# A change to a kernel

A Trainium2 kernel in raw Bass. Each change is traced through the code before it is run; then its result is given, and at the end why.

## The inputs

From the reference program:

~~~python
D_MODEL = 2048
BATCH = 1
SEQ = 256
DEPTH = 1
HG_HEADS = 8
HG_KDIM = 128
HG_VDIM = 128
HG_QF = HG_HEADS * HG_KDIM
HG_WIDTH = HG_HEADS * HG_VDIM
HG_CHUNK = 64
AT_HEADS = 16
AT_KV_HEADS = 2
AT_HEAD_DIM = 64
AT_GROUP = AT_HEADS // AT_KV_HEADS
AT_WIDTH = AT_HEADS * AT_HEAD_DIM
AT_KV_WIDTH = AT_KV_HEADS * AT_HEAD_DIM
WINDOW = 128
BLOCK = 128
D_FF = 4 * D_MODEL
EPS = 1e-6
SPLIT_SIZES = (HG_QF, HG_QF, HG_WIDTH, HG_WIDTH, AT_WIDTH, AT_KV_WIDTH, AT_KV_WIDTH, D_MODEL, D_MODEL)
D_IN = sum(SPLIT_SIZES)
N_DIFF_HEADS = 8
DIFF_QK_DIM = 64
DIFF_V_DIM = 2 * DIFF_QK_DIM
N_DSA_HEADS = 8
DSA_HEAD_DIM = 128
N_IDX_HEADS = 16
IDX_DIM = 64
INDEX_TOPK = 256
D_FF_2 = ((8 * D_MODEL // 3 + 255) // 256) * 256
ROPE_THETA = 500000.0
ROPE_FRACTION = 4
Q_BLOCK = 128
ADA_CHUNKS = 6
RMS_EPS = 1e-6
DIFF_Q = N_DIFF_HEADS * 2 * DIFF_QK_DIM
DIFF_K = N_DIFF_HEADS * 2 * DIFF_QK_DIM
DIFF_V = N_DIFF_HEADS * DIFF_V_DIM
DSA_Q = N_DSA_HEADS * DSA_HEAD_DIM
IDX_K = IDX_DIM
def setup_inputs(seed=0):
    out = dict(first_inputs(seed))
    for name, value in second_inputs(seed + 1).items():
        if name != "x":
            out[name + "_2"] = value
    return out
def setup_inputs(seed=0):
    import zlib
    import numpy as np
    out = dict(_drawn_inputs(seed))
    spreads = {}
    factors = {'q_norm': 3.48,
     'k_norm': 3.366,
     'sinks': 6.792,
     'g_attn_pre_2': 3.259,
     'g_attn_post_2': 4.676,
     'g_ffn_pre_2': 3.479,
     'g_ffn_post_2': 4.841,
     'lambda_q1_2': 64.0,
     'lambda_k1_2': 200.0,
     'lambda_q2_2': 4.103,
     'g_diff_sub_2': 5.543}
    for name, (base, spread) in spreads.items():
        noise = np.random.default_rng([zlib.crc32(name.encode()), seed]).standard_normal(out[name].shape)
        drawn = base * np.exp(spread * noise) if base else spread * noise
        out[name] = __import__('jax').numpy.asarray(drawn.astype(out[name].dtype))
    for name, factor in factors.items():
        out[name] = (out[name] * factor).astype(out[name].dtype)
    return out
~~~

## The kernel

This version passes the check below. Parts that the changes do not touch are left out, as marked.

~~~python
from contextlib import ExitStack
import numpy as np
import concourse.bass as bass
from concourse import mybir
F32 = mybir.dt.float32
F32R = mybir.dt.float32r
I32 = mybir.dt.int32
ACT = mybir.ActivationFunctionType
ALU = mybir.AluOpType
AX = mybir.AxisListType
P = 128
T = 256
D = 2048
ND = D // P
EPS = 1e-6
NEG = -1e30
TAKEN = -3e38
TOPK = 64
SC = 3 * P
QT = (slice(0, P), slice(P, SC))
# ... lines 21 to 23 left out
C_NMIX, C_NFFN, C_GAPRE, C_GAPOST, C_GFPRE, C_GFPOST, C_C, C_LB, C_HG, C_GD, C_QN, C_KN = (
# ... lines 25 to 29 left out
    def __init__(self, before, steps, wide=None):
        self.panel = before.panel + sum(before.steps) if before else 0
# ... lines 32 to 44 left out
LF2 = Layer(L8B, ([4] * 12) * 2 + [4] * 6 + [3] * 4, wide=0)
# ... lines 46 to 74 left out
def build(nc, x, norm_mix, w_in, lb_logits, hg_norm, q_norm, k_norm, sinks, w_hg_out, w_at_out,
# ... lines 76 to 84 left out
    with ctx:
# ... lines 86 to 91 left out
        hs = at("hs", [P, ND, 2 * T], F32R, 64)
# ... lines 93 to 103 left out
        ts = at("ts", [P, 4, T], F32, 176)
        x_rows = at("x_rows", [P, 2, D], F32, 156)
        a_rows = at("a_rows", [P, 2, D], F32, 96)
        x_back = at("x_back", [P, 2, D], F32, 96)
        mix_rows = at("mix_rows", [P, 2, D], F32, 124)
        f_rows = at("f_rows", [P, 2, D], F32, 124)
        ff_rows = at("ff_rows", [P, 2, D], F32, 156)
        ga_row = at("ga_row", [P, D], F32, 148)
# ... lines 112 to 130 left out
        mod = at("mod", [P, 96], F32, 204.5)
# ... lines 132 to 141 left out
        eps = sm_cols[:, 32:33]
# ... lines 143 to 151 left out
        a1 = sm_cols[:, 64:80]
        ga = sm_cols[:, 80:96]
        a2 = sm_cols[:, 96:112]
# ... lines 155 to 162 left out
        row_sq = [sm_cols[:, 128 + 8 * i:136 + 8 * i] for i in range(5)]
        row_sum = [sm_cols[:, 168 + 2 * i:170 + 2 * i] for i in range(5)]
        row_root = [sm_cols[:, 178 + 2 * i:180 + 2 * i] for i in range(5)]
# ... lines 166 to 195 left out
        ps = ctx.enter_context(nc.psum_tensor("ps", [P, 8, 512], F32))
        sems = {}
        def sem(name):
            if name not in sems:
                sems[name] = ctx.enter_context(nc.semaphore(name))
            return sems[name]
# ... lines 202 to 205 left out
        across_done, across_copied, across_summed = sem("across_done"), sem("across_copied"), sem("across_summed")
# ... lines 207 to 216 left out
        def _(sp):
# ... lines 218 to 337 left out
        R_OUT, R_A, R_MIXED, R_F, R_FF = range(5)
        FILL_MIX, FILL_MIXED, FILL_FFN, FILL_A, FILL_ATT, FILL_F = range(6)
# ... lines 340 to 372 left out
        def _(pe):
# ... lines 374 to 397 left out
            def first_half():
                pe.wait_ge(tile_summed, 4)
                pe.wait_ge(sem("hs_lo"), 2)
# ... lines 401 to 411 left out
            def across(p, panels, b, lhs, split=None, after={}, apart=0, done=across_done):
# ... lines 413 to 417 left out
                def tokens(h, i):
# ... lines 419 to 447 left out
            def factors_across():
                pe.wait_ge(sem("row_diagonal"), 4)
                pe.wait_ge(sem("hs_lo"), ND * FILL_FFN + 12)
# ... lines 451 to 454 left out
            def out_turn(q):
                pe.wait_ge(across_summed, 2 * q + 2)
                for i in range(2):
# ... lines 458 to 460 left out
                            mm = nc.tensor.transpose(ps[:, (4, 6, 0, 2)[q] + i, a * T + t * P:a * T + (t + 1) * P],
                                                     x_rows[:, t, k * P:(k + 1) * P], ident[:])
                    mm.then_inc(sem("rows_turned"), 1)
# ... lines 464 to 470 stand in the diff
                        mm = nc.tensor.transpose(ps[:, b, a * T + i * P:a * T + (i + 1) * P],
                                                 src[:, i, (2 * j + a) * P:(2 * j + a + 1) * P], ident[:])
                    if i:
                        mm.then_inc(sem("rows_turned"), 1)
# ... lines 475 to 482 left out
            def pair_sums(ns, b, part=None):
                for n in part or ns:
                    _, kind, row, _ = pair_norms[n]
# ... lines 486 to 503 left out
            def first_turn(j):
                pe.wait_ge(x_loaded[j // 2], 16)
                if j >= 4:
                    pe.wait_ge(sem("hs_lo"), 2 * (j - 4) + 2)
# ... lines 508 to 520 left out
            def vectors_turn():
                pe.wait_ge(vectors_loaded, 16 * N_VECTORS)
                pe.wait_ge(sem("hs_lo"), 10)
# ... lines 524 to 538 left out
            nc.tensor.transpose(ps[:, 3, 0:ND], rows2[0:ND, :], ident[0:ND, 0:ND]).then_inc(sem("vectors_turned"), 1)
# ... lines 540 to 542 left out
            step(0, 0, 0, 0, FULL, from_hs, split=(sem("hs_lo"), 0), done=1,
                 after=dict([(h, first_turn_after(2 + h)) for h in range(1, 5)] + [(5, last_turns)]))
            pe.wait_ge(sem("hs_lo"), ND)
# ... lines 546 to 638 left out
            def swa_mix(u):
# ... lines 640 to 643 left out
                for part in range(3):
                    for j, m in enumerate(heads):
                        dst = ps[half(m), 6, (0, P, P)[part]:(P, T, T)[part]]
# ... lines 647 to 708 left out
                    pe.wait_ge(sem("hs_lo"), ND * FILL_MIXED + 4 * q - 4)
# ... lines 710 to 718 left out
                    pe.wait_ge(sem("hs_lo"), ND * FILL_MIXED + (12, 16)[d // 2])
                across(L4.panel + 4 * d, 4, (4, 6, 0, 2)[d], mixed_part,
                       split=(sem("hs_lo"), ND * FILL_MIXED) if d == 0 else None,
# ... lines 722 to 728 left out
                        pe.wait_ge(sem("hs_lo"), ND * FILL_FFN + 8)
# ... lines 730 to 732 left out
                         split=(sem("hs_lo"), ND * FILL_FFN) if (c, s) == (0, 0) else None,
# ... lines 734 to 848 left out
            step(L7.panel, 0, L7.step, 0, FULL, from_hs, split=(sem("hs_lo"), ND * FILL_A),
                 after={h: turn_after(0, 3 + h) for h in range(5)})
# ... lines 851 to 888 left out
            pe.wait_ge(sem("hs_lo"), ND * FILL_ATT + 8)
# ... lines 890 to 896 left out
            for s in range(4):
# ... lines 898 to 901 left out
                across(L8B.panel + 2 * s, 2, 2 * s, diff_part,
                       split=(sem("hs_lo"), ND * FILL_ATT + 8) if s == 0 else None, apart=4 if s == 3 else 0)
            rows_turns(1)
            ff2_lo = sem("ff2_lo")
            def hidden_turn(c, g, u):
# ... lines 907 to 909 left out
                elif c == 2 and u == 0:
                    pe.wait_ge(across_summed, 54)
# ... lines 912 to 920 left out
            for c in range(3):
                up = LF2.panel + 48 * c
                steps, panels = (8, 4) if c < 2 else (6, 3)
                for s in range(steps):
# ... lines 925 to 927 left out
                    if s < 2:
                        if c == 0:
                            pe.wait_ge(across_summed, 42 + 2 * s)
                        elif c == 1:
                            pe.wait_ge(across_copied, 10 + 2 * s)
                        else:
                            pe.wait_ge(across_summed, 50 + 2 * s)
# ... lines 935 to 937 left out
                    across(up + 4 * s, 4, 2 * (g % 2), normed_part,
                           split=(sem("hs_lo"), ND * FILL_F) if g == 0 else None, after=after, done=sem("gate_done"))
# ... lines 940 to 949 left out
        def _(pool):
# ... lines 951 to 954 left out
        def _(act):
            def feed(h, dp):
                if h >= N_HALVES:
                    return
                slot, q = (h // 2) % RAW_SLOTS, h % 2
                if h == 0:
                    act.wait_ge(sem("first_loaded"), 16)
                elif q == 0 or h == 1:
                    act.wait_ge(raw_loaded[slot], PANEL_INC * (h // 8 + 1) + PANEL_INC // 4 * dp)
                act.wait_ge(half_used, h + 2 * dp + 1)
                nc.scalar.activation(wh[:, h % WH_SLOTS, :], raw[:, slot, HALF * q:HALF * (q + 1)], ACT.Copy
                                     ).then_inc(wh_ready, 1)
                at_half = h + 2 * dp - 4
                if at_half == 2 * LG.panel + 50:
                    act.wait_ge(sem("swa_out_lo"), 8)
                for n in ADA_LOADED.get(at_half, []):
                    ada_load(n)
                if at_half in ADA_OUT:
                    m = ADA_OUT[at_half]
                    act.wait_ge(ada_folded, m + 2)
                    act.dma_start(ada_spill[m], ada_part[:].rearrange("p i j -> p (i j)")).then_inc(ada_spilled, 16)
                if at_half in ADA_BACK:
                    m = ADA_BACK[at_half]
                    act.wait_ge(ada_spilled, 16 * (m + 1))
                    if m:
                        act.wait_ge(ada_read, m)
                    quarters = ada_spill[m].rearrange("(r c) (i j) -> c r i j", r=4, i=4)
                    for i in range(4):
                        act.dma_start(ada_quarters[32 * i:32 * i + 32, :, :], quarters[:, :, i, :]
                                      ).then_inc(ada_back, 16)
# ... lines 985 to 989 left out
            def copy_halves(t, dt, p_end, dp, widths=(P, P, P, P)):
                last = len(widths) - 1
                for n, m in enumerate(widths):
# ... lines 993 to 997 left out
                    nc.scalar.activation(te[0:m, n, :], ps[0:m, bank(t, n), T:2 * T], ACT.Copy
                                         ).then_inc(half_copied, 1 if n < 3 and n < last else 4 - n)
            def row_square(q, i, x, d, r, ready, n, junk=unused):
                act.wait_ge(ready, n)
                if q >= 2:
                    act.wait_ge(sem("row_squared"), q - 1)
                nc.scalar.activation(junk[:, q % 2, :], x[:, r, 512 * d:512 * d + 512], ACT.Square,
                                     accum_out=row_sq[i][:, 4 * r + d:4 * r + d + 1]).then_inc(sem("row_squared"), 1)
# ... lines 1006 to 1016 stand in the diff
                    nc.scalar.activation(hs[:, k, 0:T], ps[:, (4, 5, 6, 7, 0, 1, 2, 3)[k // 2], k % 2 * T:k % 2 * T + T],
                                         ACT.Copy, scale=cols[:, C_NFFN + k:C_NFFN + k + 1]
                                         ).then_inc(sem("hs_hi"), 1)
            def last_steps():
                for d in range(4):
                    p = L4.panel + 4 * d
                    for h in range(8):
                        feed(2 * p + h + 4, 0)
                        if (d, h) == (0, 3):
                            mixed_high(3)
                        if d and h == 1:
                            row_squares(R_OUT, x_rows, d - 1, across_summed, 2 * d - 2, junk=unused_out)
# ... lines 1029 to 1037 stand in the diff
                        act.wait_ge(across_done, a + 1)
                    else:
                        act.wait_ge(half_used, 2 * p_end + 4)
                    nc.scalar.activation(dst[:, r, 512 * d:512 * d + 512], ps[:, b + r, :], ACT.Copy
# ... lines 1042 to 1049 left out
            def pair_roots(ns, b):
# ... lines 1051 to 1053 left out
                nc.scalar.activation(rstd[0:64, 1, :], ps[0:64, b, 0:T], ACT.Sqrt, bias=eps[0:64, :],
                                     scale=1.0 / 64).then_inc(sem("set_rooted"), 1)
# ... lines 1056 to 1060 left out
            nc.scalar.activation(cols[:, 0:ND], ps[:, 3, 0:ND], ACT.Copy).then_inc(sem("cols_ready"), 1)
            def x_square(t):
# ... lines 1063 to 1066 left out
                if t:
                    act.wait_ge(sem("x_squared"), 2)
                    nc.scalar.activation(x_root, x_sum, ACT.Sqrt, bias=eps, scale=1.0 / D).then_inc(sem("x_rooted"), 1)
            def first_high(j):
                act.wait_ge(sem("xn_turned"), j + 1)
                for a in range(2):
                    k = 2 * j + a
                    nc.scalar.activation(hs[:, k, 0:T], ps[:, 4 + j % 4, a * T:(a + 1) * T], ACT.Copy,
                                         scale=cols[:, C_NMIX + k:C_NMIX + k + 1]).then_inc(sem("hs_hi"), 1)
# ... lines 1076 to 1081 left out
            def setup_funcs():
                act.wait_ge(sem("setup_values"), 1)
                nc.scalar.activation(csil, cols[:, C_C:C_C + ND], ACT.Silu).then_inc(sem("setup_funcs"), 1)
# ... lines 1085 to 1093 left out
            for s in range(2):
                for h in range(8):
# ... lines 1096 to 1100 left out
                    if (s, h) == (0, 6):
# ... lines 1102 to 1104 left out
                        nc.scalar.activation(bada, ps[:, 4, 0:96], ACT.Copy).then_inc(sem("cols_ready"), 1)
# ... lines 1106 to 1109 left out
                    if (s, h) == (1, 5):
                        act.wait_ge(sem("norm_summed"), 1)
                        nc.scalar.activation(rstd[:, 0, :], ps[:, 0, 0:T], ACT.Copy).then_inc(sem("rooted"), 1)
# ... lines 1113 to 1122 left out
            def hg_values(d):
                for i in range(2):
# ... lines 1125 to 1128 left out
                    nc.scalar.activation(z[:, Z_HI + 4 * d:Z_HI + 4 * d + 4, i * P:(i + 1) * P],
                                         ps[:, 4 * d + i, :].rearrange("p (h c) -> p h c", h=4), ACT.Copy,
                                         scale=x_root[:, i:i + 1]).then_inc(sem("v_ready"), 1)
# ... lines 1132 to 1136 left out
            def hg_exps(lo, n, shifted):
                b = slice(lo % 4, lo % 4 + n)
                act.wait_ge(sem("hg_shifted"), shifted)
                nc.scalar.activation(eb[:, b, :], ea[:, b, :], ACT.Exp, scale=-1.0).then_inc(sem("hg_exp"), 1)
# ... lines 1141 to 1211 left out
            def heads_of_first(n):
# ... lines 1213 to 1229 left out
                if n == 28:
                    for h in range(8):
                        act.wait_ge(sem("hg_gated"), h // 2 + 1)
                        nc.scalar.activation(ohg[:, h, 0:T], z[:, Z_HI + h, :], ACT.Copy).then_inc(sem("ohg_hi"), 1)
# ... lines 1234 to 1266 left out
            def mixed_high(q):
                for k in range(4 * q, 4 * q + 4):
                    act.wait_ge(sem("mixed_turned"), k // 2 + 1)
                    nc.scalar.activation(hs[:, k, 0:T], ps[:, (4, 0)[q % 2] + k % 4 // 2, k % 2 * T:k % 2 * T + T], ACT.Copy
                                         ).then_inc(sem("hs_hi"), 1)
# ... lines 1272 to 1288 left out
            def hidden(c):
                for s in range(4):
# ... lines 1291 to 1304 left out
                    for n in range(4):
                        act.wait_ge(sem("ff_value"), 16 * c + 4 * s + n + 1)
                        nc.scalar.activation(ff[:, 4 * s + n, 0:T], ts[:, n, :], ACT.Copy
                                             ).then_inc(sem("ff_hi"), 1)
            spill_v = xt_spill.rearrange("p (r d) -> p r d", r=2)
            def x_spill(d):
                act.wait_ge(across_summed, 32 + 2 * d + 2)
                act.dma_start(spill_v[:, :, 512 * d:512 * d + 512], x_rows[:, :, 512 * d:512 * d + 512]
                              ).then_inc(sem("xt_spilled"), 16)
            def down(c):
                for d in range(4):
                    p = LF1.panel + 16 + 4 * d
# ... lines 1317 to 1326 stand in the diff
                        feed(2 * p + h + 4, 32 * c)
                        if c == 3 and d and h == 1:
                            row_squares(R_A, x_rows, d - 1, across_summed, 30 + 2 * d)
# ... lines 1330 to 1377 left out
            def diff_pt(u):
# ... lines 1379 to 1382 left out
                nc.scalar.activation(pt1[:, u % 2, :], ps[:, 6, 0:3 * P], ACT.Copy).then_inc(DIFF["pt_ready"], 1)
            def diff_high(u):
                act.wait_ge(DIFF["mixed"], u + 1)
                nc.scalar.activation(z[:, Z_DV + u, :], ps[:, 7, 0:T], ACT.Copy).then_inc(DIFF["out_hi"], 1)
            def attention_high(tiles):
                for j in tiles:
                    src = z[:, (Z_SQ if j < 8 else Z_DV - 8) + j, :]
                    nc.scalar.activation(hs[:, j, 0:T], src, ACT.Copy).then_inc(sem("hs_hi"), 1)
            def heads_of_second(n):
                if n == 25:
# ... lines 1393 to 1396 left out
                    nc.scalar.activation(iw, ps[:, 6, 2 * P:2 * P + 32].rearrange("p (a c) -> p a c", a=2), ACT.Copy,
                                         scale=1.0 / 32).then_inc(sem("v_ready"), 1)
# ... lines 1399 to 1410 left out
                if n == 88:
                    act.wait_ge(sem("row_spilled"), 16)
                    act.wait_ge(sem("hs_lo"), ND * FILL_ATT + 8)
                    act.dma_start(ga_row[:], row_spill[0:1, :].to_broadcast([P, D])).then_inc(sem("row_loaded"), 16)
# ... lines 1415 to 1427 left out
                if n == 90:
                    act.wait_ge(sem("spread_in"), 48)
                    nc.scalar.activation(spread[:], spread_in2[:], ACT.Copy).then_inc(sem("spread_loaded"), 1)
# ... lines 1431 to 1440 left out
                if n == 98:
                    act.wait_ge(DIFF["turned"], 8)
                    act.dma_start(x_back[:], spill_v).then_inc(sem("xt_reloaded"), 16)
# ... lines 1444 to 1486 left out
            for s in range(4):
# ... lines 1488 to 1493 left out
                rows_out(40 + s, p + 2, 2 * (s % 2), mix_rows, s)
            for s in range(4):
                p = L8B.panel + 2 * s
                for h in range(4 if s < 3 else 0):
                    feed(2 * p + h + 4, 0)
                    if s and h == 1:
                        row_squares(R_MIXED, mix_rows, s - 1, across_summed, 38 + 2 * s)
# ... lines 1501 to 1517 stand in the diff
            hs_high(1, 2)
            feed(2 * LF2.panel + 3, 0)
            def hidden_high(g, u):
                act.wait_ge(sem("ff2_turned"), g + 1)
                nc.scalar.activation(ff[:, u:u + 2, 0:T], ps[:, 4 + g % 2, :].rearrange("p (a t) -> p a t", a=2), ACT.Copy
# ... lines 1523 to 1539 left out
            for c in range(2):
                for s in range(8):
                    gated(LF2.panel + 48 * c + 4 * s, 8 * c + s, 2 * s)
                for d in range(4):
                    p = LF2.panel + 48 * c + 32 + 4 * d
                    for h in range(8):
# ... lines 1546 to 1552 left out
                        if (c, d, h) == (1, 3, 0):
                            act.wait_ge(sem("row_spilled"), 32)
                            act.dma_start(gf_row[:], row_spill[1:2, :].to_broadcast([P, D])
                                          ).then_inc(sem("row_loaded"), 16)
                    if c == 0:
                        rows_out(48 + d, p + 4, 2 * d, ff_rows, d)
            for s in range(6):
                gated(LF2.panel + 96 + 4 * s, 16 + s, 2 * s)
            for d in range(4):
                p = LF2.panel + 120 + 3 * d
                for h in range(6):
                    feed(2 * p + h + 4, 0)
                    if (d, h) == (0, 2):
                        hidden_high(21, 10)
                        nc.scalar.activation(m8[:, 0, 0:1], eps, ACT.Sqrt)
# ... lines 1568 to 1576 stand in the diff
                              ).then_inc(sem("out_stored"), 16)
        @block.vector
        def _(dve):
            chain = [0]
            def link(ins):
                chain[0] += 1
                ins.then_inc(sem("dve_chain"), 1)
                dve.wait_ge(sem("dve_chain"), chain[0])
                return ins
            def feed(h, dp):
                if h >= N_HALVES:
                    return
                slot, q = (h // 2) % RAW_SLOTS, h % 2
                dve.wait_ge(wh_ready, h + 2 * dp + 1)
                nc.vector.tensor_tensor(wl[:, h % WH_SLOTS, :], raw[:, slot, HALF * q:HALF * (q + 1)],
                                        wh[:, h % WH_SLOTS, :], ALU.subtract).then_inc(wl_ready, 1)
                at_half = h + 2 * dp - 4
                if at_half in ADA_FOLDED:
                    ada_fold(ADA_FOLDED[at_half])
                if at_half in ADA_CLOSED:
                    ada_close(ADA_CLOSED[at_half])
                if at_half in ADA_ADDED:
                    ada_add(ADA_ADDED[at_half] // 16, ADA_ADDED[at_half] % 16)
            def ada_add(chunk, k):
                dve.wait_ge(ada_loaded[k % 4], 64 * chunk + 16 * (k // 4 + 1))
                if k == 0:
                    dve.wait_ge(ada_folded, chunk + 1)
                    ins = nc.vector.tensor_scalar(ada_acc[:], ada_ring[0], csil[:, 0:1], None, ALU.mult)
                else:
                    dve.wait_ge(ada_used, 16 * chunk + k + 4)
                    ins = nc.vector.scalar_tensor_tensor(out=ada_acc[:], in0=ada_ring[k % 4], scalar=csil[:, k:k + 1],
                                                         in1=ada_acc[:], op0=ALU.mult, op1=ALU.add)
                ins.then_inc(ada_used, 1)
# ... lines 1610 to 1617 left out
            def ada_close(chunk):
# ... lines 1619 to 1621 left out
                nc.vector.tensor_tensor(sums, sums, bada[:, 8 * chunk:8 * chunk + 8], ALU.add).then_inc(ada_read, 1)
# ... lines 1623 to 1626 left out
            def totals_of_x(t, tiles):
                for n, dst in enumerate(tiles):
                    dve.wait_ge(half_copied, 4 * t + n + 1)
                    nc.vector.tensor_tensor(dst, ps[:, bank(t, n), 0:T], te[:, n, :], ALU.add).then_inc(sem("dve_part"), 1)
# ... lines 1631 to 1637 left out
            def scale_first(tiles):
                dve.wait_ge(sem("rooted"), 1)
                dve.wait_ge(tile_summed, 12)
                for n, dst in enumerate(tiles):
                    nc.vector.tensor_tensor(dst, dst, rstd[:, 0, :], ALU.mult).then_inc(sem("dve_part"), 1)
            def summed(t, dt, n):
                dve.wait_ge(tile_summed, 4 * (t + dt) + n + 9)
            def ffn_low(q):
                for k in range(4 * q, 4 * q + 4):
                    dve.wait_ge(sem("hs_hi"), ND * FILL_FFN + k + 1)
                    nc.vector.scalar_tensor_tensor(
                        out=hs[:, k, T:2 * T], in0=ps[:, (4, 5, 6, 7, 0, 1, 2, 3)[k // 2], k % 2 * T:k % 2 * T + T],
                        scalar=cols[:, C_NFFN + k:C_NFFN + k + 1], in1=hs[:, k, 0:T],
                        op0=ALU.mult, op1=ALU.subtract).then_inc(sem("hs_lo"), 1)
            def last_steps():
                for d in range(4):
                    for h in range(8):
                        feed(2 * L4.panel + 8 * d + h + 4, 0)
                        if (d, h) == (0, 3):
                            mixed_low(3)
                        if d == 3 and h in (3, 5):
                            ffn_low(h // 2 - 1)
# ... lines 1660 to 1666 stand in the diff
                                            ).then_inc(sem("hs_lo"), 1)
            def row_add(a, p_end, b, dst, src, d, r):
                if r == 0:
                    dve.wait_ge(across_done, a + 1)
                else:
                    dve.wait_ge(half_used, 2 * p_end + 4)
                c = slice(512 * d, 512 * d + 512)
                nc.vector.tensor_tensor(dst[:, r, c], src[:, r, c], ps[:, b + r, :], ALU.add).then_inc(across_summed, 1)
            def rows_add(a, p_end, b, dst, src, d):
                for r in range(2):
                    row_add(a, p_end, b, dst, src, d, r)
            def rows_gain(y, row, d, r, count):
# ... lines 1679 to 1688 stand in the diff
            FIRST, OTHERS = slice(0, 1), slice(1, 2)
            FILLS = [(R_A, x_rows, a_rows, a1, mod[:, 0:ND], FILL_A), (R_F, x_back, f_rows, a2, mod[:, 48:48 + ND], FILL_F)]
            def rows_normed(f, q, r):
                i, src, dst, _, _, _ = FILLS[f]
# ... lines 1693 to 1727 stand in the diff
                link(nc.vector.tensor_copy(factors[0:64, :], rstd[0:64, 1, :]))
                nc.vector.tensor_tensor(factors[64:P, :], rstd[0:64, 1, :], factors[0:64, :], ALU.subtract
                                        ).then_inc(sem("set_inverted"), 1)
            def pair_scale(ns, banks, part=None):
                for i, n in enumerate(ns):
                    if part is not None and n not in part:
                        continue
                    t0, _, _, gain = pair_norms[n]
                    dve.wait_ge(sem("pair_spread"), n + 1)
                    nc.vector.scalar_tensor_tensor(out=z[:, t0:t0 + 2, :], in0=z[:, t0:t0 + 2, :], scalar=gain,
# ... lines 1738 to 1741 left out
            nc.vector.memset(eps, EPS).then_inc(sem("consts_set"), 1)
# ... lines 1743 to 1755 left out
            def first_low(j):
                dve.wait_ge(sem("hs_hi"), 2 * j + 2)
                for a in range(2):
                    k = 2 * j + a
                    nc.vector.scalar_tensor_tensor(out=hs[:, k, T:2 * T], in0=ps[:, 4 + j % 4, a * T:(a + 1) * T],
                                                   scalar=cols[:, C_NMIX + k:C_NMIX + k + 1], in1=hs[:, k, 0:T],
                                                   op0=ALU.mult, op1=ALU.subtract).then_inc(sem("hs_lo"), 1)
# ... lines 1763 to 1896 left out
            def hg_advance(h):
                dve.wait_ge(sem("hg_kv"), 2 * h + 2)
                for c in range(3):
                    kv = kv_sums(c)
                    if c == 0:
                        ins = nc.vector.tensor_copy(st[:, h % 2, 0, :], kv)
                    else:
                        dve.wait_ge(sem("hg_state"), 3 * h + c)
                        ins = nc.vector.scalar_tensor_tensor(
# ... lines 1906 to 2004 left out
            def mixed_low(q):
                for k in range(4 * q, 4 * q + 4):
                    dve.wait_ge(sem("hs_hi"), ND * FILL_MIXED + k // 2 * 2 + 2)
                    nc.vector.tensor_tensor(hs[:, k, T:2 * T],
                                            ps[:, (4, 0)[q % 2] + k % 4 // 2, k % 2 * T:k % 2 * T + T], hs[:, k, 0:T],
                                            ALU.subtract).then_inc(sem("hs_lo"), 1)
# ... lines 2011 to 2064 left out
            def ffn_down(c):
                for d in range(4):
                    p = LF1.panel + 32 * c + 16 + 4 * d
                    for h in range(8 if (c, d) != (3, 3) else 4):
                        feed(2 * p + h + 4, 0)
                        if (c, d, h) == (3, 0, 0):
                            dve.wait_ge(ada_read, 4)
                            modulate(a1, 16, C_GAPRE, 1.0)
                    if (c, d) != (3, 3):
                        rows_add(22 + 4 * c + d, p + 4, (4, 6, 0, 2)[d], x_rows, x_rows, d)
            def modulate(dst, m0, c0, one):
                link(nc.vector.scalar_tensor_tensor(out=dst, in0=mod[:, m0:m0 + ND], scalar=one,
                                                    in1=cols[:, c0:c0 + ND], op0=ALU.add, op1=ALU.mult))
            for c in range(4):
# ... lines 2079 to 2093 stand in the diff
                t0, n, w = ropes[r]
                dve.wait_ge(sem(f"rope_rolled{r % 4}"), 64 * (r // 4 + 1))
                if r >= 2:
                    dve.wait_ge(sem("rope_done"), r - 1)
                nc.vector.tensor_tensor(ts[:, 2 * (r % 2):2 * (r % 2) + n, :], rolled[:, r % 4, 0:n, :],
# ... lines 2099 to 2103 left out
            def rope_add(r):
                t0, n, _ = ropes[r]
                dve.wait_ge(sem("rope_cos"), r + 1)
                nc.vector.tensor_tensor(z[:, t0:t0 + n, :], z[:, t0:t0 + n, :], ts[:, 2 * (r % 2):2 * (r % 2) + n, :],
                                        ALU.add).then_inc(sem("rope_done"), 1)
            def index_add(i):
                dve.wait_ge(sem("idx_relu"), i + 1)
                for qt in range(2):
                    if i:
                        dve.wait_ge(sem("idx_added"), 2 * i + qt - 1)
                    nc.vector.scalar_tensor_tensor(out=sc[:, QT[qt]], in0=rl[:, i % 4, QT[qt]],
                                                   scalar=iw[:, qt, i:i + 1], in1=sc[:, QT[qt]],
                                                   op0=ALU.mult, op1=ALU.add).then_inc(sem("idx_added"), 1)
            picked = sem("picked")
            def pick(r):
# ... lines 2119 to 2121 left out
                for find in (True, False):
                    for qt in range(2):
                        if n >= 2:
                            dve.wait_ge(picked, n - 1)
                        if find:
                            ins = nc.vector.max(m8[:, qt, :], sc[:, QT[qt]])
                        else:
                            ins = nc.vector.match_replace(sc[:, QT[qt]], m8[:, qt, :], sc[:, QT[qt]], TAKEN)
                        ins.then_inc(picked, 1)
# ... lines 2131 to 2136 left out
            def mask_and_max(v, u, scale, add):
                b = u % 4
                for j in range(2):
                    dve.wait_ge(v["scored"], 2 * u + j + 1)
                    nc.vector.scalar_tensor_tensor(out=smw1[:, b, j, :], in0=ps[:, 4 + j, 0:SC], scalar=scale,
                                                   in1=add[:], op0=ALU.mult, op1=ALU.add).then_inc(v["masked"], 1)
# ... lines 2143 to 2164 left out
            def diff_weigh(u):
# ... lines 2166 to 2173 left out
                for qt in range(2):
                    p1, p2 = smw1[:, b, 0, QT[qt]], smw1[:, b, 1, QT[qt]]
                    dve.wait_ge(DIFF["weighted"], 4 * u + qt + 1)
                    nc.vector.scalar_tensor_tensor(out=p1, in0=p1, scalar=rs4[:, b, qt:qt + 1], in1=p2,
                                                   op0=ALU.mult, op1=ALU.add).then_inc(DIFF["weighted"], 1)
            def attention_low(tiles):
                for j in tiles:
                    dve.wait_ge(sem("hs_hi"), ND * FILL_ATT + j + 1)
                    src = z[:, (Z_SQ if j < 8 else Z_DV - 8) + j, :]
                    nc.vector.tensor_tensor(hs[:, j, T:2 * T], src, hs[:, j, 0:T], ALU.subtract
                                            ).then_inc(sem("hs_lo"), 1)
            def heads_of_second(n):
# ... lines 2186 to 2193 left out
                if n == 32:
                    modulate(a2, 64, C_GFPRE, 1.0)
                    modulate(ga, 32, C_GAPOST, 0.0)
                    nc.vector.memset(row_sum[R_MIXED], 0.0).then_inc(sem("gain_ready"), 1)
# ... lines 2198 to 2232 left out
                        total(L7.step + s, 0, n, z[0:m, t0, :], m=m, inc=2 if m < P else 1)
            for n in range(24, 104):
                feed(2 * L7.panel + n + 4, 0)
# ... lines 2236 to 2246 stand in the diff
            for s in range(3):
                p = L8B.panel + 2 * s
                for h in range(4):
                    feed(2 * p + h + 4, 0)
                    if s and h == 2:
                        if s == 1:
                            dve.wait_ge(sem("row_loaded"), 16)
                        for r in range(2):
                            mixed_gain(s - 1, r, last + 2 * s - 1 + r)
                dve.wait_ge(across_copied, 2 * s + 2)
# ... lines 2257 to 2283 stand in the diff
                nc.vector.tensor_tensor(ff[:, u:u + 2, T:2 * T], ps[:, 4 + g % 2, :].rearrange("p (a t) -> p a t", a=2),
                                        ff[:, u:u + 2, 0:T], ALU.subtract).then_inc(sem("ff2_lo"), 2)
            def gated(p, g, u):
# ... lines 2287 to 2298 left out
            for c in range(2):
                for s in range(8):
                    gated(LF2.panel + 48 * c + 4 * s, 8 * c + s, 2 * s)
                for d in range(4):
                    p = LF2.panel + 48 * c + 32 + 4 * d
                    for h in range(8):
# ... lines 2305 to 2307 left out
                        if (c, d, h) == (1, 1, 0):
                            dve.wait_ge(ada_read, 12)
                            modulate(gf, 80, C_GFPOST, 0.0)
                            nc.vector.memset(row_sum[R_FF], 0.0).then_inc(sem("gain_ready"), 1)
# ... lines 2312 to 2316 left out
            def ff_into_x(r):
                for d in range(4):
                    c = slice(512 * d, 512 * d + 512)
                    dve.wait_ge(sem("row_gained"), 8 + 2 * d + r + 1)
                    nc.vector.scalar_tensor_tensor(out=x_back[:, r, c], in0=ff_rows[:, r, c],
                                                   scalar=row_root[R_FF][:, r:r + 1], in1=x_back[:, r, c],
                                                   op0=ALU.mult, op1=ALU.add).then_inc(sem("row_updated"), 1)
            last = 8 * R_FF
            for d in range(4):
                p = LF2.panel + 120 + 3 * d
                for h in range(6):
# ... lines 2328 to 2330 left out
                    if d and h == 2:
                        if d == 1:
                            dve.wait_ge(sem("row_loaded"), 32)
                        for r in range(2):
# ... lines 2335 to 2347 stand in the diff
    return nc
def constants():
    f32 = np.float32
# ... lines 2351 to 2396 left out
~~~

## The check

Each version is built for the chip and then run in the instruction-level simulator with its race detector on. The run must end, and the outputs must be finite and agree with the reference within bounds. A version can fail by a data race, a semaphore race, a deadlock, NaN or inf, wrong values, a read of memory that it has not written, or a refusal by the build. The simulator fills memory that was never written with NaN and refuses most reads of bytes that still belong to an earlier tile.

## Change 1, to the kernel above

~~~diff
--- before.py
+++ after.py
@@ -464,7 +464,7 @@
             def rows_turn(f, j, tokens=(0, 1)):
                 src, b = (a_rows, f_rows)[f], 4 * f + j % 4
                 if j >= 4:
-                    pe.wait_ge(sem("hs_value"), ND * f + 2 * (j - 4) + 2)
+                    pe.wait_ge(sem("hs_hi"), ND * (FILL_A, FILL_F)[f] + 2 * (j - 4) + 2)
                 for i in tokens:
                     pe.wait_ge(sem("rows_normed"), 8 * f + 4 * i + j // 2 + 1)
                     for a in range(2):
@@ -1006,11 +1006,15 @@
             def row_squares(i, x, d, ready, n, junk=unused):
                 for r in range(2):
                     row_square(8 * i + 2 * d + r, i, x, d, r, ready, n + r + 1, junk)
-            def row_roots(i, count, tokens=slice(0, 2)):
+            def row_root_of(i, r, squares, count):
                 act.wait_ge(sem("row_reduced"), count)
-                nc.scalar.activation(row_root[i][:, tokens], row_sum[i][:, tokens], ACT.Sqrt, bias=eps, scale=1.0 / D
+                act.wait_ge(sem("row_squared"), squares)
+                nc.scalar.activation(row_root[i][:, r:r + 1], row_sq[i][:, 4 * r + 3:4 * r + 4], ACT.Sqrt,
+                                     bias=row_sum[i][:, r:r + 1], scale=1.0 / D).then_inc(sem("row_rooted"), 1)
+            def row_roots(i, count):
+                act.wait_ge(sem("row_reduced"), count)
+                nc.scalar.activation(row_root[i], row_sum[i], ACT.Sqrt, bias=eps, scale=1.0 / D
                                      ).then_inc(sem("row_rooted"), 1)
-            FIRST, OTHERS = slice(0, 1), slice(1, 2)
             def ffn_high(q):
                 for k in range(4 * q, 4 * q + 4):
                     act.wait_ge(sem("rows_turned"), k // 2 + 1)
@@ -1029,9 +1033,20 @@
                         if d == 3 and h in (2, 4, 6):
                             ffn_high(h // 2 - 1)
             def hs_high(f, j):
+                gain, shift, fill = ((a1, mod[:, 0:ND], FILL_A), (a2, mod[:, 48:48 + ND], FILL_F))[f]
+                if j:
+                    act.wait_ge(sem("rows_turned"), 8 * f + j + 9)
                 for k in (2 * j, 2 * j + 1):
-                    act.wait_ge(sem("hs_value"), ND * f + k + 1)
-                    nc.scalar.activation(hs[:, k, 0:T], ts[:, k % 4, :], ACT.Copy).then_inc(sem("hs_hi"), 1)
+                    if j == 0:
+                        act.wait_ge(sem("hs_value"), 2 * f + k + 1)
+                        ins = nc.scalar.activation(hs[:, k, 0:T], ts[:, k % 4, :], ACT.Copy)
+                    else:
+                        if k >= 4:
+                            act.wait_ge(sem("hs_lo"), ND * fill + k - 3)
+                        for dst in (ts[:, k % 4, :], hs[:, k, 0:T]):
+                            ins = nc.scalar.activation(dst, ps[:, 4 * f + j % 4, (k % 2) * T:(k % 2 + 1) * T],
+                                                       ACT.Identity, bias=shift[:, k:k + 1], scale=gain[:, k:k + 1])
+                    ins.then_inc(sem("hs_hi"), 1)
             def rows_out(a, p_end, b, dst, d):
                 for r in range(2):
                     if r == 0:
@@ -1317,10 +1332,10 @@
                     for h in range(8):
                         if (c, d, h) == (3, 3, 4):
                             row_square(8 * R_A + 6, R_A, x_rows, 3, 0, across_summed, 39)
-                            row_roots(R_A, 2, FIRST)
+                            row_root_of(R_A, 0, 8 * R_A + 7, 2)
                         if (c, d, h) == (3, 3, 7):
                             row_square(8 * R_A + 7, R_A, x_rows, 3, 1, across_summed, 40)
-                            row_roots(R_A, 3, OTHERS)
+                            row_root_of(R_A, 1, 8 * R_A + 8, 2)
                             hs_high(0, 0)
                             hs_high(0, 1)
                             hs_high(0, 2)
@@ -1501,17 +1516,17 @@
             last = 8 * R_MIXED
             row_squares(R_MIXED, mix_rows, 2, across_summed, 44)
             row_square(last + 6, R_MIXED, mix_rows, 3, 0, across_summed, 47)
-            row_roots(R_MIXED, 4, FIRST)
+            row_root_of(R_MIXED, 0, last + 7, 3)
             feed(2 * LF2.panel, 0)
             for d in range(4):
                 row_square(last + 7 + d, R_F, x_back, d, 0, sem("row_updated"), d + 1)
+            row_root_of(R_F, 0, last + 11, 4)
             row_square(last + 11, R_MIXED, mix_rows, 3, 1, across_summed, 48)
-            row_roots(R_MIXED, 5, OTHERS)
+            row_root_of(R_MIXED, 1, last + 12, 3)
             feed(2 * LF2.panel + 1, 0)
-            row_roots(R_F, 6, FIRST)
             for d in range(4):
                 row_square(last + 12 + d, R_F, x_back, d, 1, sem("row_updated"), d + 5)
-            row_roots(R_F, 7, OTHERS)
+            row_root_of(R_F, 1, last + 16, 5)
             hs_high(1, 0)
             hs_high(1, 1)
             feed(2 * LF2.panel + 2, 0)
@@ -1568,9 +1583,9 @@
                     if d and h == 1:
                         row_squares(R_FF, ff_rows, d - 1, across_summed, 54 + 2 * d)
             row_square(8 * R_FF + 6, R_FF, ff_rows, 3, 0, across_summed, 63)
-            row_roots(R_FF, 8, FIRST)
+            row_root_of(R_FF, 0, 8 * R_FF + 7, 6)
             row_square(8 * R_FF + 7, R_FF, ff_rows, 3, 1, across_summed, 64)
-            row_roots(R_FF, 9, OTHERS)
+            row_root_of(R_FF, 1, 8 * R_FF + 8, 6)
             for q in range(4):
                 act.wait_ge(sem("row_updated"), 12 + q + 1)
                 act.dma_start(out[0, P:T, 512 * q:512 * q + 512], x_back[:, 1, 512 * q:512 * q + 512]
@@ -1660,7 +1675,8 @@
                     if d == 0:
                         dve.wait_ge(sem("xt_reloaded"), 16)
                     rows_add(18 + d, L4.panel + 4 * d + 4, (4, 6, 0, 2)[d], x_rows, x_rows, d)
-            def hs_low(fill, j):
+            def hs_low(f, j):
+                fill = FILLS[f][5]
                 for k in (2 * j, 2 * j + 1):
                     dve.wait_ge(sem("hs_hi"), ND * fill + k + 1)
                     nc.vector.tensor_tensor(hs[:, k, T:2 * T], ts[:, k % 4, :], hs[:, k, 0:T], ALU.subtract
@@ -1679,10 +1695,16 @@
                 dve.wait_ge(sem("row_squared"), count)
                 c = slice(512 * d, 512 * d + 512)
                 nc.vector.tensor_tensor(y[:, r, c], y[:, r, c], row[:, c], ALU.mult).then_inc(sem("row_gained"), 1)
-            def rows_reduce(i, squares, tokens=slice(0, 2)):
+            def rows_reduce(i, squares):
                 dve.wait_ge(sem("row_squared"), squares)
-                nc.vector.tensor_reduce(row_sum[i][:, tokens], row_sq[i].rearrange("p (r d) -> p r d", r=2)[:, tokens, :],
-                                        AX.X, ALU.add).then_inc(sem("row_reduced"), 1)
+                nc.vector.tensor_reduce(row_sum[i], row_sq[i].rearrange("p (r d) -> p r d", r=2), AX.X, ALU.add
+                                        ).then_inc(sem("row_reduced"), 1)
+            def rows_reduce_most(i, squares, tokens=slice(0, 2)):
+                dve.wait_ge(sem("row_squared"), squares)
+                most = row_sq[i].rearrange("p (r d) -> p r d", r=2)[:, tokens, 0:3]
+                link(nc.vector.tensor_reduce(row_sum[i][:, tokens], most, AX.X, ALU.add))
+                nc.vector.tensor_scalar(row_sum[i][:, tokens], row_sum[i][:, tokens], 1.0 / D, EPS, ALU.mult, ALU.add
+                                        ).then_inc(sem("row_reduced"), 1)
             def rows_invert(i, count, tokens=slice(0, 2)):
                 dve.wait_ge(sem("row_rooted"), count)
                 link(nc.vector.reciprocal(row_root[i][:, tokens], row_root[i][:, tokens]))
@@ -1693,35 +1715,29 @@
                 c = slice(512 * q, 512 * q + 512)
                 nc.vector.tensor_scalar(dst[:, r, c], src[:, r, c], row_root[i][:, r:r + 1], None, ALU.mult
                                         ).then_inc(sem("rows_normed"), 1)
-            def rows_value(f, j):
-                _, _, _, gain, shift, fill = FILLS[f]
-                dve.wait_ge(sem("rows_turned"), 8 * f + j + 9)
-                for k in (2 * j, 2 * j + 1):
-                    if k >= 4:
-                        dve.wait_ge(sem("hs_lo"), ND * fill + k - 3)
-                    nc.vector.tensor_scalar(ts[:, k % 4, :], ps[:, 4 * f + j % 4, (k % 2) * T:(k % 2 + 1) * T],
+            def rows_value(f):
+                _, _, _, gain, shift, _ = FILLS[f]
+                dve.wait_ge(sem("rows_turned"), 8 * f + 9)
+                for k in range(2):
+                    nc.vector.tensor_scalar(ts[:, k, :], ps[:, 4 * f, k * T:(k + 1) * T],
                                             gain[:, k:k + 1], shift[:, k:k + 1], ALU.mult, ALU.add
                                             ).then_inc(sem("hs_value"), 1)
             def rows_fill(f, next_half, late=None):
-                fill = FILLS[f][5]
                 rows_normed(f, 0, 1)
-                rows_value(f, 0)
                 rows_normed(f, 1, 1)
-                hs_low(fill, 0)
-                rows_value(f, 1)
+                rows_value(f)
+                hs_low(f, 0)
                 if late is not None:
                     feed(late, 0)
-                hs_low(fill, 1)
-                rows_value(f, 2)
+                hs_low(f, 1)
                 feed(next_half, 0)
-                hs_low(fill, 2)
+                hs_low(f, 2)
                 rows_normed(f, 2, 1)
                 rows_normed(f, 3, 1)
                 feed(next_half + 1, 0)
             def rows_fill_on(f, h):
                 if h < 5:
-                    rows_value(f, 3 + h)
-                    hs_low(FILLS[f][5], 3 + h)
+                    hs_low(f, 3 + h)
             def pair_invert(ns):
                 dve.wait_ge(sem("set_rooted"), PN_SETS.index(ns) + 1)
                 link(nc.vector.reciprocal(rstd[0:64, 1, :], rstd[0:64, 1, :]))
@@ -2079,15 +2095,14 @@
                 ffn_up(c)
                 ffn_down(c)
             last = LF1.panel + 128
+            rows_reduce_most(R_A, 8 * R_A + 6)
             row_add(37, last, 2, x_rows, x_rows, 3, 0)
-            rows_reduce(R_A, 8 * R_A + 7, FIRST)
             rows_invert(R_A, 2, FIRST)
             for q in range(4):
                 rows_normed(0, q, 0)
             feed(2 * last, 0)
             row_add(37, last, 2, x_rows, x_rows, 3, 1)
             feed(2 * last + 1, 0)
-            rows_reduce(R_A, 8 * R_A + 8, OTHERS)
             rows_invert(R_A, 3, OTHERS)
             rows_fill(0, 2 * last + 2)
             def rope_parts(r):
@@ -2236,11 +2251,16 @@
                 heads_of_second(n)
             def mixed_gain(d, r, count):
                 rows_gain(mix_rows, ga_row, d, r, count)
+            def mixed_gain_of_last(r):
+                dve.wait_ge(across_summed, 46 + r + 1)
+                c = slice(1536, 2048)
+                nc.vector.tensor_tensor(ff_rows[:, r, c], mix_rows[:, r, c], ga_row[:, c], ALU.mult
+                                        ).then_inc(sem("row_gained"), 1)
             def mixed_into_x(r):
                 for d in range(4):
                     c = slice(512 * d, 512 * d + 512)
                     dve.wait_ge(sem("row_gained"), 2 * d + r + 1)
-                    nc.vector.scalar_tensor_tensor(out=x_back[:, r, c], in0=mix_rows[:, r, c],
+                    nc.vector.scalar_tensor_tensor(out=x_back[:, r, c], in0=(mix_rows if d < 3 else ff_rows)[:, r, c],
                                                    scalar=row_root[R_MIXED][:, r:r + 1], in1=x_back[:, r, c],
                                                    op0=ALU.mult, op1=ALU.add).then_inc(sem("row_updated"), 1)
             last = 8 * R_MIXED
@@ -2257,27 +2277,26 @@
                 rows_add(44 + s, p + 2, 2 * s, mix_rows, mix_rows, s)
             for r in range(2):
                 mixed_gain(2, r, last + 5 + r)
+            rows_reduce_most(R_MIXED, last + 6)
             dve.wait_ge(across_copied, 8)
             row_add(47, LF2.panel, 6, mix_rows, mix_rows, 3, 0)
-            rows_reduce(R_MIXED, last + 7, FIRST)
-            mixed_gain(3, 0, last + 7)
+            mixed_gain_of_last(0)
             rows_invert(R_MIXED, 4, FIRST)
             dve.wait_ge(sem("xt_reloaded"), 32)
             mixed_into_x(0)
+            rows_reduce_most(R_F, last + 10, FIRST)
             row_add(47, LF2.panel, 6, mix_rows, mix_rows, 3, 1)
-            feed(2 * LF2.panel, 0)
-            rows_reduce(R_MIXED, last + 12, OTHERS)
-            mixed_gain(3, 1, last + 12)
-            rows_invert(R_MIXED, 5, OTHERS)
-            rows_reduce(R_F, last + 11, FIRST)
-            mixed_into_x(1)
-            rows_invert(R_F, 6, FIRST)
+            rows_invert(R_F, 5, FIRST)
             rows_normed(1, 0, 0)
             rows_normed(1, 1, 0)
-            rows_reduce(R_F, last + 16, OTHERS)
+            mixed_gain_of_last(1)
+            rows_invert(R_MIXED, 6, OTHERS)
+            mixed_into_x(1)
+            feed(2 * LF2.panel, 0)
+            rows_reduce_most(R_F, last + 15, OTHERS)
+            rows_invert(R_F, 7, OTHERS)
             rows_normed(1, 2, 0)
             rows_normed(1, 3, 0)
-            rows_invert(R_F, 7, OTHERS)
             rows_fill(1, 2 * LF2.panel + 2, late=2 * LF2.panel + 1)
             def hidden_low(g, u):
                 dve.wait_ge(sem("ff2_hi"), g + 1)
@@ -2335,13 +2354,12 @@
                             rows_gain(ff_rows, gf_row, d - 1, r, last + 2 * d - 1 + r)
                 if d < 3:
                     rows_add(56 + d, p + 3, 2 * d, ff_rows, ff_rows, d)
+            rows_reduce_most(R_FF, last + 6)
             row_add(59, N_PANELS, 6, ff_rows, ff_rows, 3, 0)
-            rows_reduce(R_FF, last + 7, FIRST)
             rows_gain(ff_rows, gf_row, 3, 0, last + 7)
             rows_invert(R_FF, 8, FIRST)
             ff_into_x(0)
             row_add(59, N_PANELS, 6, ff_rows, ff_rows, 3, 1)
-            rows_reduce(R_FF, last + 8, OTHERS)
             rows_gain(ff_rows, gf_row, 3, 1, last + 8)
             rows_invert(R_FF, 9, OTHERS)
             ff_into_x(1)
~~~

### Trace

1. Hunks in order.
- PE `rows_turn`: the bank-reuse wait moves from `hs_value` to `hs_hi`.
- ACT `row_root_of`: one column, squared part plus a bias from `row_sum`. `row_roots` loses its tokens argument.
- ACT `hs_high`: for j>=1 it reads PSUM bank 4f+j%4 itself and writes both `ts` and `hs`.
- ACT call sites: new counts for R_A, R_MIXED, R_F and R_FF.
- DVE `hs_low`, `rows_reduce_most`, `rows_value` (k=0,1 only), `rows_fill`, `rows_fill_on`.
- DVE tails of LF1, L8B and LF2: reordered. `mixed_gain_of_last` writes `ff_rows`.

2. `row_reduced`. R_OUT takes 1, as the old counts 2..9 imply. DVE then increments for R_A (2), R_MIXED (3), R_F first (4), R_F others (5), R_FF (6). ACT waits 2,2,3,3,4,5,6,6, each naming the matching reduction.

3. `row_rooted`. ACT order is R_A 2,3; MIXED0 4; F0 5; MIXED1 6; F1 7; FF 8,9. DVE inverts with 2,3,4, then F FIRST 5, MIXED OTHERS 6, F OTHERS 7, then 8,9. The swap of 5 and 6 is made on both sides.

4. `row_squared`, with last=16 for R_MIXED. The d=2 squares end at 22, and `rows_reduce_most(R_MIXED, last + 6)` waits 22. Square 22 gives 23 (root waits last+7). F token 0 is q=23..26; its first three end at 26 = last+10. MIXED (3,1) is q=27, giving 28 = last+12. F token 1 is q=28..31; three done is 31 = last+15, all is 32 = last+16. R_A waits 14, which ACT reaches at (3,3,1); R_FF waits 38, reached at d=3, h=1. Every count fits.

5. Could DVE's partial reduction race with ACT's accumulator? The view is `[:, tokens, 0:3]`, columns 4r..4r+2, while ACT writes 4r+3. The bytes are disjoint. The value is sqrt(sq3/D + (sum of three/D + EPS)), the same mean. The in-place `tensor_scalar` follows a `link`, so that read-after-write is waited. ACT's read of its own accumulator waits on `row_squared`.

6. Operands in `hs_high`: scale and bias are [P,1] pointers and the source is PSUM, legal for ScalarE by the Trainium skill's page on activation LUTs, which gives func(scale*in+bias). That equals the old mult then add. Who orders `a1` and `mod` before ACT? DVE writes `a1` at (3,0,0) with a `link`, after `ada_read` 4. ACT waits `rows_turned`, PE waits `rows_normed`, and DVE issues that later. `a2` at n==32 is likewise earlier, and its chunks follow those of the shift 48:64.

7. `hs_value` now counts 2 per fill: 1,2 for f=0 and 3,4 for f=1. ACT waits 2f+k+1, so k=0,1 gives exactly those.

8. `ts` slot reuse. k=2,3 have no `hs_lo` wait, though ACT now writes slots DVE used to write. Is an older DVE read still open? ACT waits `rows_turned` 8f+10; that turn needs `rows_normed` from DVE, issued after all earlier FFN or rope reads of `ts`. For k=4 ACT waits `hs_lo` ND*fill+1, DVE's read of k=0. For k=15 it waits ND*fill+12, the read of k=11. Closed.

9. Two activations carry one increment. DVE waits `hs_hi` k+1 and reads `ts`, written by the first. The Trainium skill's PSUM page describes ScalarE's queue as strict FIFO; it does not spell out completion order between two ACTIVATEs. Both run the same size through one pipeline and the increment is on the later, so its firing covers the first under that FIFO. A small doubt remains.

10. PSUM banks. PE j=4 rewrites bank 4f after `hs_hi` +2; ACT's k=0,1 copies waited on `hs_value`, hence on DVE's bank reads. j=5 waits +4, covering ACT's reads of k=2,3; j=7 waits +8. DVE touches only bank 4f while ACT reads banks 4f+1 and up. At f=1, bank 7 is read by `row_add(47,...,3,1)`, still issued before the first `rows_normed(1,...)`, so the transposes into banks 6 and 7 follow it. Later matmuls into fill banks follow `hs_lo`, itself after `hs_hi`.

11. `mixed_gain_of_last` writes `ff_rows[:, r, 1536:]` at 162..164 and 170..172 KiB. `mix_rows` is 124..140, `ga_row` 148..156, `x_back` 96..112. Does the square's junk buffer `unused` lie there? It is used with `x_rows` (156..172) live for R_A and with `ff_rows` live for R_FF, so a passing kernel keeps it apart. Attention buffers are in left-out lines; their results had gone through `hs` into PE, and `row_add` waits `across_done` 48. ACT's later `rows_out` into `ff_rows` follows LF2 products, hence these reads.
Its waits: `across_summed` 47 and 48, exact. `row_gained` reaches 7 then 8, which `mixed_into_x` awaits at d=3.

12. `f_rows` lies on `mix_rows`, and `rows_normed(1,0,0)` now runs before `mixed_into_x(1)`. It overwrites row 0 only, whose DVE reads ended in `mixed_into_x(0)` and whose ACT squares ended by 23. Row 1 is overwritten in `rows_normed(1,*,1)`, after `mixed_into_x(1)` and after root 6, which waited 28. No overlap of lives.

13. Deadlock in the L8B tail. ACT: root MIXED0, feed(2*LF2.panel), F squares 0 (`row_updated` 1..4), root F0 (reduced 4), MIXED square (`across_summed` 48), root 6, feed(+1), F squares 1 (5..8), root 7. DVE: into_x(0) gives 1..4; the reduction waits 26; `row_add` waits `half_used` 2*LF2.panel+4, needing only halves already fed; invert 5; gain; invert 6; into_x(1) gives 5..8; feed; reduction. DVE's delayed feed is needed by neither PE's last L8B halves nor ACT's roots. Each wait points to an earlier item.

14. Fill order. `hs_high(0,2)` needs `hs_lo` +1,+2 from `hs_low(f,0)`, issued before `feed(next_half,0)`. ACT fed 2*last+2 at h==6, before `hs_high`, so DVE's feed is served. For f=1, `hs_low(1)` needs `hs_high(1,1)`, which needs only a turn. PE's j=4 needs `hs_hi` +2, reached long before.

15. The unseen ACT lines must not use the removed `FIRST` or tokens; no printed line does. No fault stands. The riskiest new access is ACT's write of `ts` with only the second activation incrementing. It is closed by `act.wait_ge(sem("rows_turned"), 8 * f + j + 9)`, the `hs_lo` wait and FIFO order. The forecast is a pass.

Verdict before the run: it passes the check (chance of passing: 86 in 100).

### Result

The version passed the check. It also gave the right result on a Trainium2 chip.

## Why change 1 passed

A near version failed with a data race:

~~~text
PsumBankConflict: PSUM bank conflict (core 0): Activation READ(ps) and the earlier DVE READ(ps) both use PSUM bank 0, partitions 0-31, and nothing orders them: the earlier instruction is DVE instruction #1406 and engine Activation is only synchronized with DVE instructions through #1403.
[cut]
~~~

From that version to this one (the hunks that bear on the fault; one other is left out):

~~~diff
--- before.py
+++ after.py
@@ -465,5 +465,4 @@
                 src, b = (a_rows, f_rows)[f], 4 * f + j % 4
                 if j >= 4:
-                    pe.wait_ge(sem("hs_value"), ND * f + 2 * (j - 4) + 2)
                     pe.wait_ge(sem("hs_hi"), ND * (FILL_A, FILL_F)[f] + 2 * (j - 4) + 2)
                 for i in tokens:
@@ -1035,9 +1034,18 @@
                             ffn_high(h // 2 - 1)
             def hs_high(f, j):
-                gain, shift = ((a1, mod[:, 0:ND]), (a2, mod[:, 48:48 + ND]))[f]
-                act.wait_ge(sem("rows_turned"), 8 * f + j + 9)
+                gain, shift, fill = ((a1, mod[:, 0:ND], FILL_A), (a2, mod[:, 48:48 + ND], FILL_F))[f]
+                if j:
+                    act.wait_ge(sem("rows_turned"), 8 * f + j + 9)
                 for k in (2 * j, 2 * j + 1):
-                    nc.scalar.activation(hs[:, k, 0:T], ps[:, 4 * f + j % 4, (k % 2) * T:(k % 2 + 1) * T], ACT.Identity,
-                                         bias=shift[:, k:k + 1], scale=gain[:, k:k + 1]).then_inc(sem("hs_hi"), 1)
+                    if j == 0:
+                        act.wait_ge(sem("hs_value"), 2 * f + k + 1)
+                        ins = nc.scalar.activation(hs[:, k, 0:T], ts[:, k % 4, :], ACT.Copy)
+                    else:
+                        if k >= 4:
+                            act.wait_ge(sem("hs_lo"), ND * fill + k - 3)
+                        for dst in (ts[:, k % 4, :], hs[:, k, 0:T]):
+                            ins = nc.scalar.activation(dst, ps[:, 4 * f + j % 4, (k % 2) * T:(k % 2 + 1) * T],
+                                                       ACT.Identity, bias=shift[:, k:k + 1], scale=gain[:, k:k + 1])
+                    ins.then_inc(sem("hs_hi"), 1)
             def rows_out(a, p_end, b, dst, d):
                 for r in range(2):
@@ -1709,11 +1716,9 @@
                 nc.vector.tensor_scalar(dst[:, r, c], src[:, r, c], row_root[i][:, r:r + 1], None, ALU.mult
                                         ).then_inc(sem("rows_normed"), 1)
-            def rows_value(f, j):
-                _, _, _, gain, shift, fill = FILLS[f]
-                dve.wait_ge(sem("rows_turned"), 8 * f + j + 9)
-                for k in (2 * j, 2 * j + 1):
-                    if k >= 4:
-                        dve.wait_ge(sem("hs_lo"), ND * fill + k - 3)
-                    nc.vector.tensor_scalar(ts[:, k % 4, :], ps[:, 4 * f + j % 4, (k % 2) * T:(k % 2 + 1) * T],
+            def rows_value(f):
+                _, _, _, gain, shift, _ = FILLS[f]
+                dve.wait_ge(sem("rows_turned"), 8 * f + 9)
+                for k in range(2):
+                    nc.vector.tensor_scalar(ts[:, k, :], ps[:, 4 * f, k * T:(k + 1) * T],
                                             gain[:, k:k + 1], shift[:, k:k + 1], ALU.mult, ALU.add
                                             ).then_inc(sem("hs_value"), 1)
@@ -1721,11 +1726,9 @@
                 rows_normed(f, 0, 1)
                 rows_normed(f, 1, 1)
-                rows_value(f, 0)
+                rows_value(f)
                 hs_low(f, 0)
-                rows_value(f, 1)
                 if late is not None:
                     feed(late, 0)
                 hs_low(f, 1)
-                rows_value(f, 2)
                 feed(next_half, 0)
                 hs_low(f, 2)
@@ -1735,5 +1738,4 @@
             def rows_fill_on(f, h):
                 if h < 5:
-                    rows_value(f, 3 + h)
                     hs_low(f, 3 + h)
             def pair_invert(ns):
~~~

The place most likely to break is shared PSUM reading in the fill, now that ACT computes `hs` from `ps` itself. Every tile pair keeps one reader. For j=0 DVE's `rows_value` reads bank 4f, and ACT takes `ts` after `act.wait_ge(sem("hs_value"), 2 * f + k + 1)`. For j>=1 ACT alone reads the bank, writing both `ts` and `hs`, and DVE's `hs_low` reads only those.

ACT comes back to bank 4f at j=4. That is ordered through PE: `rows_turn` waits `hs_hi` +2, which the ACT copies reach only after `hs_value`, and ACT then waits `rows_turned` 8f+13.

In the near version `hs_high` and `rows_value(f, j)` both read `ps[:, 4 * f + j % 4, ...]` after the same `rows_turned` count, and neither waited for the other. The message reports ACT and DVE reads of bank 0, with ACT synchronized through DVE #1403 but not #1406. The pair is likely the two engines' reads in the fill f=0, with j=0 or 4.

The message supplies the rule for read against read. The Trainium skill's PSUM page agrees: ScalarE and VectorE reads of one bank and quadrant collide on the chip.

The trace in hindsight. The forecast was right. Step 10 comes nearest to deciding it, by tying ACT's k=0,1 copies to `hs_value`.

Step 10 is false at "ACT reads banks 4f+1 and up": j=4 gives 4f + 4%4 = 4f, so ACT does read bank 4f. The same step's `hs_hi` +2 wait, with `rows_turned` 8f+13, orders it after DVE.

Step 15 names the `ts` write with one increment as the riskiest access; the near run shows it was the bank shared by two readers.

The doubt in step 9 met no fault in the simulator, and the chip run gave the right result. Step 11 rests on the unprinted address of `unused`, step 6 on unprinted waits before `n == 32`, and step 2's starting count on an unprinted R_OUT reduction.

To carry over. When a second engine starts computing from PSUM what another engine computed, check for each bank, including its reuse a few tiles later, that the two engines' reads are ordered by a semaphore, since read against read also conflicts.
